# A change to a kernel

A Trainium2 kernel in raw Bass. Each change is traced through the code before it is run; then its result is given, and at the end why.

## The inputs

From the reference program:

~~~python
D_MODEL = 1024
BATCH = 1
SEQ = 512
DEPTH = 1
GDN_HEADS = 4
GDN_HEAD_DIM = 128
GDN_WIDTH = GDN_HEADS * GDN_HEAD_DIM
CONV_WIDTH = 4
CHUNK = 64
SWA_HEADS = 8
SWA_HEAD_DIM = 64
SWA_WIDTH = SWA_HEADS * SWA_HEAD_DIM
DILATED_CONFIGS = ((128, 1), (512, 4), (2048, 16))
BAND_BLOCK = 128
MIX_WIDTH = GDN_WIDTH + SWA_WIDTH
IN_SIZES = (3 * GDN_WIDTH, GDN_WIDTH, GDN_HEADS, GDN_HEADS, SWA_WIDTH, SWA_WIDTH, SWA_WIDTH)
IN_COLS = sum(IN_SIZES)
IN_SPLITS = tuple(int(c) for c in np.cumsum(IN_SIZES)[:-1])
D_FF = 2816
FFN_CONV_WIDTH = 3
RMS_EPS = 1e-6
L2_EPS = 1e-6
SSM_GROUP = 16
SSM_STATE = 64
SSM_WIDTH = D_MODEL // 2
SSM_GROUPS = SSM_WIDTH // SSM_GROUP
HEAD_DIM = 64
N_HEADS = D_MODEL // HEAD_DIM
N_KV = N_HEADS // 4
HPG = N_HEADS // N_KV
ATTN_WIDTH = N_HEADS * HEAD_DIM
KV_WIDTH = N_KV * HEAD_DIM
CMP_BLOCK = 32
CMP_STRIDE = 16
CMP_HIDDEN = 4 * HEAD_DIM
SLC_BLOCK = 64
SLC_TOPK = 16
WINDOW = 512
Q_CHUNK = 64
FORCED_SCORE = 1e4
N_GROUPS = 4
EPS = 1e-6
def setup_inputs(seed=0):
    out = dict(first_inputs(seed))
    for name, value in second_inputs(seed + 1).items():
        if name != "x":
            out[name + "_2"] = value
    return out
def setup_inputs(seed=0):
    import zlib
    import numpy as np
    out = dict(_drawn_inputs(seed))
    spreads = {}
    factors = {'ln1': 2.932,
     'gdn_norm': 5.278,
     'ln2': 3.687,
     'ada_b_2': 3.891,
     'norm1_g_2': 8.0,
     'ssm_lam_re_2': 8.0,
     'ssm_lam_im_2': 5.3,
     'ssm_log_dt_2': 5.835,
     'ssm_b_re_2': 7.019,
     'ssm_b_im_2': 7.405,
     'ssm_c_re_2': 8.0,
     'ssm_c_im_2': 7.351,
     'nsa_cmp_pos_2': 8.0,
     'norm2_g_2': 3.656,
     'moe_b_group_2': 8.0,
     'moe_b_expert_2': 8.0,
     'final_g_2': 2.786}
    for name, (base, spread) in spreads.items():
        noise = np.random.default_rng([zlib.crc32(name.encode()), seed]).standard_normal(out[name].shape)
        drawn = base * np.exp(spread * noise) if base else spread * noise
        out[name] = __import__('jax').numpy.asarray(drawn.astype(out[name].dtype))
    for name, factor in factors.items():
        out[name] = (out[name] * factor).astype(out[name].dtype)
    return out
~~~

## The kernel

This version passes the check below. Parts that the changes do not touch are left out, as marked.

~~~python
import math
from contextlib import ExitStack
from dataclasses import dataclass
import numpy as np
import concourse.bass as bass
from concourse import mybir
F32 = mybir.dt.float32
ALU = mybir.AluOpType
ACT = mybir.ActivationFunctionType
AX = mybir.AxisListType.X
NEG = -1e30
U32 = mybir.dt.uint32
F32R = mybir.dt.float32r
NSLOT = 4
NEXP = 32
NDYN = 16
NPAIR = NEXP // 2
# ... lines 18 to 24 left out
    at, n = {}, 0
    for name, *shape in items:
        w = int(np.prod(shape))
        at[name] = (n, shape)
# ... lines 29 to 76 left out
    def up(self, name, *key, by=1):
        self.n[name] = self.n.get(name, 0) + by
        self.value[(name, *key)] = self.n[name]
        return self.sem(name), by
    def at(self, name, *key):
        return self.sem(name), 1 if self.counted is None else self.counted[0][(name, *key)]
    def bank_now(self, *key):
        return self.ps[:, self.place[key], :]
    def bank(self, *key):
        return self.ps[:, 0 if self.counted is None else self.counted[1][key], :]
class Chain:
    def __init__(self, e, s, name):
        self.e, self.s, self.name = e, s, name
    def __call__(self, ins, *key):
        sem, by = self.s.up(self.name, *key)
        ins.then_inc(sem, by)
        self.e.wait_ge(sem, self.s.n[self.name])
# ... lines 94 to 97 left out
        self.held = set()
        self.next = {}
    def take(self, key, *until, hold=False, among=tuple(range(8))):
        turn = self.next.get(among, 0)
        while among[turn] in self.held:
            turn = (turn + 1) % len(among)
        b = among[turn]
        self.next[among] = (turn + 1) % len(among)
        for sig in self.out[b]:
            self.pe.wait_ge(*self.s.at(*sig))
        self.out[b] = until
        self.s.place[key] = b
        if hold:
            self.held.add(b)
        return self.ps[:, b, :]
    def drop(self, key):
        self.held.discard(self.s.place[key])
class Memory:
    def __init__(self, nc, ctx):
        self.nc, self.ctx, self.n = nc, ctx, 0
        self.A = ctx.enter_context(nc.sbuf_tensor("arena", [128, BASE], F32))
        self.PS = ctx.enter_context(nc.psum_tensor("banks", [128, 8, 512], F32))
        dram = lambda name, rows: nc.dram_tensor(name, (rows, 1024), F32, kind="Internal").ap()
        self.xs_d, self.xb_d, self.y_d = dram("xs_rows", 512), dram("x_rows", 512), dram("y_rows", 1024)
        self.ring = [self.at(SLOT * i, SLOT) for i in range(NSLOT)]
# ... lines 123 to 125 left out
        hx, units = self.upper(upper, "hx", [128, 2, 8, 512], F32R), self.upper(upper, "units", [128, 4, 2, 512], F32R)
        self.hx = {"in": hx}
        self.units = {"in": units}
# ... lines 129 to 158 left out
    def at(self, o, *shape):
        n = math.prod(shape)
        if o < BASE:
            assert o + n <= BASE, (o, n)
            ap = self.A[:, o:o + n]
        else:
            ap = self.plain[:, o - self.plain_at:o - self.plain_at + n]
        if len(shape) == 2:
            ap = ap.rearrange("p (a b) -> p a b", a=shape[0])
        elif len(shape) == 3:
            ap = ap.rearrange("p (a b c) -> p a b c", a=shape[0], b=shape[1])
        return ap
# ... lines 171 to 178 left out
    def common(self):
# ... lines 180 to 189 left out
        self.C = {n: part(self.col, COLS_AT, n) for n, *_ in COLS_ITEMS}
        self.ident, self.ones = self.K["ident"], self.K["ones"]
# ... lines 192 to 198 stand in the diff
        p = self.pbase
        self.yT = self.new(8, 512)
# ... lines 201 to 244 left out
    def ffn_views(self):
        self.top = p = self.pbase
        self.act = self.new(22, 512)
        self.x = self.new(4, 1024)
        self.xs1 = self.at(p + 4096, 4, 1024)
# ... lines 250 to 264 stand in the diff
        self.qT = self.attT = self.new(8, 512)
        self.nsa_more = [self.new(512) for _ in range(3)]
# ... lines 267 to 279 left out
        self.ng_tmp = self.at(p + 2048, 512)
# ... lines 281 to 311 left out
        self.t1, self.t2, self.sc = [self.at(p + 2048 + 512 * i, 512) for i in range(3)]
# ... lines 313 to 319 left out
        self.x4 = self.at(xo, 4, 1024)
# ... lines 321 to 327 left out
    def moe_views(self):
# ... lines 329 to 333 left out
        self.go, self.ge = new(4, 4), new(4, 4)
# ... lines 335 to 352 left out
        self.top = BASE
        self.gud = new(4096)
# ... lines 355 to 360 stand in the diff
        self.xTd = self.cst[:, c + 1024:c + 2048].rearrange("p (k n) -> p k n", k=8)
        self.sgbd = self.cst[:, c + 2048:c + 2304]
def flat2(ap):
    return [ap[:, 2 * i:2 * i + 2, :].rearrange("p a b -> p (a b)") for i in range(2)]
# ... lines 365 to 372 left out
H4 = [slice(128 * h, 128 * h + 128) for h in range(4)]
H64 = [slice(0, 64), slice(64, 128)]
def H128(i):
    return slice(128 * i, 128 * i + 128)
# ... lines 377 to 395 left out
class Plan:
    def __init__(self, m, I):
        self.chunks, self.ring, self.unit, self.step_of = {}, {}, {}, {}
# ... lines 399 to 403 left out
        for n in range(2):
            self.load(f"w_out{n}", I["w_out"][n], 1 + n)
        self.turn = 3
        for c in range(11):
# ... lines 408 to 418 stand in the diff
            self.load(f"cmp{kv}", I["cmp_w1"][kv])
        self.load("glu", I["glu"])
        self.load("ssm_wo", I["ssm_wo"])
# ... lines 422 to 434 left out
        for n in range(2):
            self.add(Chunk(f"w_out{n}", f"w_out{n}", w8(r(f"w_out{n}")), 8, "mid", True, m.yT))
        for c in range(11):
            self.add(Chunk(f"gu{c}", f"gu{c}", w8(r(f"gu{c}")), 8, "mid", False, lo="VG"))
        for n in range(2):
# ... lines 440 to 446 stand in the diff
        w = r("glu")[:, 0:2048].rearrange("p (k n) -> p k n", k=4)
        self.add(Chunk("glu", "glu", w, 4, "late", False, m.uT, (("merge_act", "gelu"),)))
        for c in range(2):
            self.add(Chunk(f"w2_{6 + c}", f"w2_{6 + c}", w8(r(f"w2_{6 + c}")), 8, "late", False))
# ... lines 451 to 459 left out
    def load(self, name, src, slot=None):
        if slot is None:
            slot = self.turn
            self.turn = (slot + 1) % NSLOT
        self.ring[name] = (slot, src)
    def units_of(self, part):
        return sum(p == part for p, _ in self.step_of)
    def add(self, c):
        c.acc = c.acc or c.name
        self.chunks[c.name] = c
# ... lines 470 to 474 left out
    def narrow(self, name, part):
        u = self.units_of(part)
        self.unit[name] = u
        self.step_of[part, u] = ("narrow", name)
# ... lines 479 to 512 left out
def act_program(nc, m, s, p, I):
    a, at, up = nc.scalar, s.at, s.up
    K, C = m.K, m.C
    func = a.activation
    def copy(dst, src, scale=1.0):
        return func(dst, src, ACT.Copy, scale=scale)
    def fence(i):
        a.drain().then_inc(*up("fence_act", i))
        a.wait_ge(*at("fence_pe", i))
        a.wait_ge(*at("fence_dve", i))
        a.wait_ge(*at("fence_pool", i))
    def rms(n, x, junk):
        for t in (0, 2):
            if n == "ln1":
                a.wait_ge(*at(f"x_in{t}"))
            if t:
                a.wait_ge(*at("norm_act", "sq", n, 0))
            func(junk, x[:, t, :], ACT.Square, accum_out=m.ss[:, t:t + 1]).then_inc(*up("norm_act", "sq", n, t))
        root(n, m.r4, m.rs_tmp[:, 0:4])
    def root(n, r, mean):
        a.wait_ge(*at("norm_dve", "mean", n))
        func(r, mean, ACT.Sqrt).then_inc(*up("norm_act", "root", n))
    def to_hx(n, part, scale, tmps):
        for f in range(8):
            hi = m.hx[part][:, 0, f, :]
            if tmps is None:
                a.wait_ge(*at("norm_pe", "xt", n, f))
                copy(hi, s.bank("hx", n, f), scale[:, f:f + 1]).then_inc(*up("norm_act", "hi", n, f))
            else:
                a.wait_ge(*at("norm_dve", "copied", n, f))
                copy(hi, tmps[f % 4]).then_inc(*up("norm_act", "hi", n, f))
    def hi_of(c, k, kind, src):
        u = p.unit[c.name, k, kind]
# ... lines 546 to 564 stand in the diff
            a.wait_ge(*at("gemm_pe", *p.step_of[part, u - 4]))
        copy(m.units[part][:, u % 4, 0, 0:8 * n], w.rearrange("p k n -> p (k n)")).then_inc(*up("gemm_act", "nhi", name))
    def item(name, i):
        c = p.chunks[name]
        b = s.bank(c.acc, i)
        if name in GU:
            f = 2 * int(name[2:]) + i % 2
            if i < 2:
                a.wait_ge(*at("gemm_pe", "step", name, c.kn - 1))
                if f >= 2:
                    a.wait_ge(*at("gemm_dve", "fconv", f - 2, 2))
                copy(m.fpad[f % 2][:, 2:514], b).then_inc(*up("gemm_act", "fpad", f))
# ... lines 577 to 602 left out
        elif name == "w2_2":
            dst = (m.kc2, m.vc2)[i // 2]
# ... lines 605 to 621 left out
    def attention(kind, np_, branches, P, T, st, dst):
        nu = 8 * np_
        for i in range(nu + 14):
            j = i - 3
            if 0 <= j < nu:
# ... lines 627 to 629 left out
                func(P[j % 6][:, 0:n], P[j % 6][:, 0:n], ACT.Exp, bias=st[:, 0, j:j + 1], scale=-1.0,
                     accum_out=st[:, 1, c:c + 1]).then_inc(*up(kind + "_act", "exp", j))
# ... lines 632 to 658 left out
    def ssm():
        for f in range(4):
            for step in range(28):
# ... lines 662 to 688 left out
                if step in (23, 25):
                    h = step // 2 - 11
                    a.wait_ge(*at("ssm_pe", "y", f, h))
                    copy(m.Yt[0:64, :, 4 * h:4 * h + 4, :].rearrange("p j g o -> p g j o"),
                         s.bank("ssm", "y", f, h)[0:64, :].rearrange("p (g j o) -> p g j o", g=4, j=8)
                         ).then_inc(*up("ssm_act", "y", f, h))
# ... lines 695 to 700 stand in the diff
    rms("ln1", m.x0, m.junk0[0])
    a.wait_ge(*at("dma_col"))
    to_hx("ln1", "in", C["ln1"], None)
    for c, name in enumerate(WIN):
# ... lines 705 to 714 left out
    ch = Chain(a, s, "gdn_act")
    def squares(t):
        for i in range(2):
            a.wait_ge(*at("gdn_dve", "qkv", t, i))
            for h in range(4):
                func(m.gjunk[8 * t + 4 * i + h], (m.qt, m.kt)[i][:, t, H4[h]], ACT.Square,
                     accum_out=g[:, 6 + i, 4 * t + h:4 * t + h + 1]).then_inc(*up("gdn_act", "sq", t, i, h))
# ... lines 722 to 728 left out
    ch(func(G3(11), G3(11), ACT.Exp, scale=-1.0))
# ... lines 730 to 740 left out
        for n, dst in enumerate((m.KT, m.BT, m.QT, m.DT)):
# ... lines 742 to 764 left out
    for c in range(8):
        t, rows = c // 2, H64[c % 2]
        a.wait_ge(*at("gdn_pe", "o", c))
        copy(m.O[rows, t, :], s.bank("gdn", "o", c)[rows, :]).then_inc(*up("gdn_act", "O", c))
        if c % 2:
            a.wait_ge(*at("gdn_act", "O", c))
            for h in range(4):
                func(m.Y[:, t, H4[h]], m.O[:, t, H4[h]], ACT.Square,
                     accum_out=g[:, 1, 4 * t + h:4 * t + h + 1]).then_inc(*up("gdn_act", "osq", t, h))
    root("go", g[:, 1, :], m.rs_tmp[:, 0:16])
    for f in (0, 2):
        a.wait_ge(*at("gdn_pe", "yT", f))
        copy(m.yT[:, f, :], s.bank("gdn", "yT", f), C["gdn"][:, 0:1]).then_inc(*up("gdn_act", "yT", f))
# ... lines 778 to 806 stand in the diff
         ACT.Sigmoid).then_inc(*up("gemm_act", "rows", "wng"))
    for i in range(4):
        item("w2_5", i)
    fence(13)
    a.dma_start(m.sb.rearrange("p a g i -> p (a g i)"), I["ssm_bc"]).then_inc(*up("dma_ssm", by=16))
# ... lines 812 to 886 left out
    for i in range(NPAIR):
# ... lines 888 to 892 left out
        if i % 2:
            a.wait_ge(*at("moe_pe", "gud", i))
            if d:
                a.wait_ge(*at("moe_pe", "aTd", d - 1))
# ... lines 897 to 903 left out
        rows_out("dn", i, out_of(i))
        if i % 2 == 0 and i:
# ... lines 906 to 921 stand in the diff
    tt, ts, stt = v.tensor_tensor, v.tensor_scalar, v.scalar_tensor_tensor
    SUB, ADD, MUL = ALU.subtract, ALU.add, ALU.mult
    RND, INV2PI = 12582912.0, 0.15915494309189535
    def fence(i):
        v.drain().then_inc(*up("fence_dve", i))
        v.wait_ge(*at("fence_pe", i))
        v.wait_ge(*at("fence_act", i))
        v.wait_ge(*at("fence_pool", i))
    def rms(n, x, junk):
        for t in (1, 3):
            if n == "ln1":
                v.wait_ge(*at(f"x_in{t}"))
            if t == 3:
                v.wait_ge(*at("norm_dve", "sq", n, 1))
            v.tensor_tensor_reduce(junk, x[:, t, :], x[:, t, :], 1.0, 0.0, MUL, ADD,
                                   m.ss[:, t:t + 1]).then_inc(*up("norm_dve", "sq", n, t))
        v.wait_ge(*at("norm_act", "sq", n, 2))
        rstd(n, m.r4, m.ss, 1024.0)
# ... lines 940 to 949 stand in the diff
        ch(tt(q, q, mean, MUL))
        ch(ts(q, q, -0.5, 1.5, MUL, ADD))
        ch(tt(r, r, q, MUL), "rstd", n)
    def scale_rows(n, dst, x):
        for t in (0, 2):
            ts(dst[:, t, :], x[:, t, :], m.r4[:, t:t + 1], None, MUL).then_inc(*up("norm_dve", "scaled", n, t))
    def to_hx(n, part, scale, bias, tmps):
        def lo(f):
            v.wait_ge(*at("norm_act", "hi", n, f))
            tt(m.hx[part][:, 1, f, :], tmps[f % 4], m.hx[part][:, 0, f, :].bitcast(F32),
               SUB).then_inc(*up("norm_dve", "lo", n, f))
        for f in range(8):
            b = s.bank("hx", n, f)
            if tmps is None:
                v.wait_ge(*at("norm_act", "hi", n, f))
                stt(m.hx[part][:, 1, f, :], b, scale[:, f:f + 1], m.hx[part][:, 0, f, :].bitcast(F32), MUL,
                    SUB).then_inc(*up("norm_dve", "lo", n, f))
            else:
                v.wait_ge(*at("norm_pe", "xt", n, f))
                if f >= 4 and f % 2:
                    v.wait_ge(*at("norm_pool", "lo", n, f - 4))
# ... lines 971 to 976 stand in the diff
        U = m.units[c.part]
        tt(U[:, u % 4, 1, :], src, U[:, u % 4, 0, :].bitcast(F32), SUB).then_inc(*up("gemm_dve", "lo", c.part, u))
    def gemm(name, before=None, between=None):
        c = p.chunks[name]
        for k in range(c.kn):
            if c.lo[k % 2] == "V":
# ... lines 983 to 989 stand in the diff
                between(k)
    def narrow(name, n, w, part, tmp):
        u = p.unit[name] % 4
        U = m.units[part]
        v.wait_ge(*at("gemm_act", "nhi", name))
        tt(U[:, u, 1, 0:8 * n], w.rearrange("p k n -> p (k n)"), U[:, u, 0, 0:8 * n].bitcast(F32),
           SUB).then_inc(*up("gemm_dve", "nlo", name))
        v.wait_ge(*at("gemm_pe", "narrow", name))
        v.tensor_copy(tmp[0:n, :], s.bank("narrow", name)[0:n, :]).then_inc(*up("gemm_dve", "narrow", name))
    def item(name, i):
# ... lines 1000 to 1032 left out
        elif name in ("w_in5", "w2_3"):
            dst, key = (m.kbT, "kb") if name == "w_in5" else (m.kTs, "kt2")
            v.wait_ge(*at(*done))
            v.tensor_copy(dst[:, i, :], b).then_inc(*up("gemm_dve", key, i))
        elif name.startswith(("w_out", "down")):
            n = int(c.acc[-1])
            x = m.x4 if name.startswith("w_out2") else m.x
            dst = x[:, i, n * 512:(n + 1) * 512]
# ... lines 1041 to 1049 left out
                v.tensor_copy(m.qT[:, f, :], b).then_inc(*up("gemm_dve", "q2", f))
        elif name == "w2_2":
            dst = (m.kc2, m.vc2)[i // 2]
# ... lines 1053 to 1059 left out
                v.tensor_copy(m.uT[:, i, :], b).then_inc(*up("gemm_dve", "u2", i))
# ... lines 1061 to 1098 left out
        ch = Chain(v, s, "swa_dve")
# ... lines 1100 to 1108 left out
        ch = Chain(v, s, "nsa_dve")
# ... lines 1110 to 1118 left out
        ch = Chain(v, s, "ssm_dve")
# ... lines 1120 to 1137 left out
        ch = Chain(v, s, "ssm_dve")
# ... lines 1139 to 1147 left out
        ch = Chain(v, s, "ssm_dve")
# ... lines 1149 to 1182 left out
        ch = Chain(v, s, "ssm_dve")
# ... lines 1184 to 1250 left out
        ins = v.memset(m.cpad[i][:, 0:3], 0.0)
# ... lines 1252 to 1254 left out
    for c, name in enumerate(WIN):
        def between(k):
            if c >= 3 and k in (0, 6):
                swa_table(2 * c - 6 + k // 6)
# ... lines 1259 to 1266 left out
    ch = Chain(v, s, "gdn_dve")
# ... lines 1268 to 1270 left out
        for i, dst in enumerate((m.qt, m.kt)):
# ... lines 1272 to 1283 left out
        ins = ts(m.gm[:, :, c, :], G3(1), K["blk"][:, 64 * c:64 * c + 1], None, MUL)
# ... lines 1285 to 1307 left out
        for n, (src, fi) in enumerate(((m.kt, 7), (m.kt, 8), (m.qt, 6))):
# ... lines 1309 to 1355 left out
    for f in (1, 3):
        v.wait_ge(*at("gdn_pe", "yT", f))
        ts(m.yT[:, f, :], s.bank("gdn", "yT", f), C["gdn"][:, 0:1], None, MUL).then_inc(*up("gdn_dve", "yT", f))
    fence(9)
# ... lines 1360 to 1372 stand in the diff
    v.wait_ge(*at("norm_dve", "fpads"))
    v.wait_ge(*at("ada_act"))
    def ada(c, ks):
        slot = p.ring[f"ada{c}"][0]
        ac, w = m.ada_acc[c % 2], w8(m.ring[slot])
        for k in ks:
            if k == 0:
                v.wait_ge(*at(f"ring{slot}", f"ada{c}"))
# ... lines 1381 to 1386 left out
            ins.then_inc(*up("gemm_dve", *(("ada", c) if k == 7 else ("ada_step", c, k))))
    def ada_add(c):
        v.wait_ge(*at("ada_pe", c))
        tt(m.mod[:, 4 * c:4 * c + 4], s.bank("ada", c)[:, 0:4], C["adab"][:, 4 * c:4 * c + 4],
           ADD).then_inc(*up("gemm_dve", "mod", c))
    for c, name in enumerate(GU):
        def between(k):
            if c and k >= 4:
# ... lines 1395 to 1430 stand in the diff
    fence(13)
    v.memset(m.kcT, 0.0).then_inc(*up("cmp_dve", "kc0"))
# ... lines 1433 to 1457 left out
    ch = Chain(v, s, "cmp_dve")
# ... lines 1459 to 1538 left out
    for i in range(NPAIR):
# ... lines 1540 to 1546 left out
        if i >= 2:
            v.wait_ge(*at("moe_pe", "dn", i - 2, 1))
# ... lines 1549 to 1555 left out
            rows_out("dnd", d - 1, more_of(d - 1))
    rows_out("dnd", NPAIR // 2 - 1, NBLK - 1)
# ... lines 1558 to 1573 stand in the diff
    SUB, ADD, MUL = ALU.subtract, ALU.add, ALU.mult
    RND = 12582912.0
    ch = Chain(v, s, "route")
    R = lambda i: m.rt[:, i, :]
    lg, go, ge, el, oh = m.lg, m.go, m.ge, m.el, m.oh
# ... lines 1579 to 1596 left out
    ch(stt(el, oh[0], NEG, el, MUL, ADD))
    first_max(el, 8, R(3), oh[1], m.mk)
    ch(tt(R(4), R(3), R(2), SUB), "esub")
    v.wait_ge(*at("route_act", "eexp"))
# ... lines 1601 to 1607 stand in the diff
        for t in range(4):
            ch(tt(mk2[k][:, t, :].rearrange("p (g e) -> p g e", g=4), bc(go[:, t, :].unsqueeze(2), 4, 8),
# ... lines 1610 to 1631 left out
        for src, dst in ((blk, bk), (pos, ik)):
# ... lines 1633 to 1668 left out
def pool_program(nc, m, s, p, I):
    g, at, up = nc.gpsimd, s.at, s.up
    K = m.K
    tt, ts = g.tensor_tensor, g.tensor_scalar
    SUB, ADD, MUL = ALU.subtract, ALU.add, ALU.mult
    def fence(i):
        g.drain().then_inc(*up("fence_pool", i))
        g.wait_ge(*at("fence_pe", i))
        g.wait_ge(*at("fence_act", i))
        g.wait_ge(*at("fence_dve", i))
    fill = Chain(g, s, "fill_pool")
    def scale_rows(n, dst, x):
        g.wait_ge(*at("norm_dve", "rstd", n))
        for t in (1, 3):
            ts(dst[:, t, :], x[:, t, :], m.r4[:, t:t + 1], None, MUL).then_inc(*up("norm_pool", "scaled", n, t))
    def to_hx(n, tmps):
        for f in range(1, 8, 2):
            g.wait_ge(*at("norm_act", "hi", n, f))
            tt(m.hx["mid"][:, 1, f, :], tmps[f % 4], m.hx["mid"][:, 0, f, :].bitcast(F32),
               SUB).then_inc(*up("norm_pool", "lo", n, f))
    def gemm(name):
        c = p.chunks[name]
        U = m.units[c.part]
        for k in range(1, c.kn, 2):
            u = p.unit[name, k, "w"]
            g.wait_ge(*at("gemm_act", "hi", c.part, u))
            tt(U[:, u % 4, 1, :], c.w[:, k, :], U[:, u % 4, 0, :].bitcast(F32),
               SUB).then_inc(*up("gemm_pool", "lo", c.part, u))
    def attention():
        for n in range(16):
            pr = n // 2
            dst = m.att[:, :, H128(pr)].rearrange("p t (a d) -> p t a d", a=2)
# ... lines 1701 to 1728 left out
                tt(hv(m.Kd[:, t, :]), hv(m.kt[:, t, :]), fac(10, t), MUL).then_inc(*up("gdn_pool", "Kd", t))
    for t in range(4):
# ... lines 1731 to 1744 stand in the diff
    fill(g.memset(m.T, 0.0), "T")
    fill(g.memset(m.Hb[:, :, 0:1], 0.0), "Hb")
    attention()
    fence(16)
    for c in range(2):
        for i in range(4):
            g.wait_ge(*at("gemm_dve", "ms", c, i))
            dst = m.mT[:, 4 * c + i, :]
            tt(dst, dst, m.tm1[i], ADD).then_inc(*up("gemm_pool", "mT", c, i))
# ... lines 1754 to 1758 left out
        ins = g.memset(ap, 0.0)
# ... lines 1760 to 1811 left out
ITEMS = {8: {2: (0,), 3: (1,), 4: (2,), 5: (3,)}, 6: {1: (0,), 2: (1,), 3: (2,), 4: (3,)}, 4: {1: (0,), 2: (1,), 3: (2, 3)}}
WIN = [f"w_in{c}" for c in range(7)]
GU = [f"gu{c}" for c in range(11)]
DOWN = [f"down{n}{i}" for n in range(2) for i in range(3)]
W2 = [f"w2_{c}" for c in range(6)]
MERGE = ["glu", "w2_6", "w2_8", "nsa_wo0", "ssm_wo0", "w2_7", "w2_9", "nsa_wo1", "ssm_wo1"]
def pe_program(nc, m, s, p):
    pe, at, up = nc.tensor, s.at, s.up
    K, C, ident, ones = m.K, m.C, m.ident, m.ones
    banks = Banks(pe, s, m.PS)
    take, drop = banks.take, banks.drop
    def tp(o, i, rows=128):
        return pe.transpose(o, i, ident[0:rows, 0:rows])
# ... lines 1825 to 1829 left out
    def fence(i):
        pe.drain().then_inc(*up("fence_pe", i))
        pe.wait_ge(*at("fence_act", i))
        pe.wait_ge(*at("fence_dve", i))
        pe.wait_ge(*at("fence_pool", i))
    def to_hx(n, src, biased):
        for f in range(8):
            b = take(("hx", n, f), ("norm_dve", "copied" if biased else "lo", n, f))
            if f == 0:
                pe.wait_ge(*at("norm_dve", "scaled", n, 2))
                pe.wait_ge(*at("norm_pool", "scaled", n, 3))
# ... lines 1841 to 1852 stand in the diff
            for i in range(4):
# ... lines 1854 to 1859 stand in the diff
            if c.act is None:
                wait_hx(hx[0], k, hx[1])
                ah, al = m.hx[hx[2]][:, 0, k, :], m.hx[hx[2]][:, 1, k, :]
            else:
                au = p.unit[name, k, "a"]
                pe.wait_ge(*at("gemm_dve", "lo", c.part, au))
# ... lines 1866 to 1876 left out
    def narrow(name, n, tmp, hx):
        U, u = m.units[p_part[name]], p.unit[name] % 4
        H = m.hx[hx[2]]
        hi, lo = U[:, u, 0, 0:8 * n], U[:, u, 1, 0:8 * n]
# ... lines 1881 to 1932 left out
        def bank(key, *until):
            return take(("ssm", *key), until, among=(7,))
# ... lines 1935 to 2092 left out
    for c in range(8):
        t, o = c // 2, 64 * (c % 2)
        rows = slice(o, o + 64)
        sc = [slice(128 * h + o, 128 * h + o + 64) for h in range(4)]
# ... lines 2097 to 2115 left out
    for f in range(4):
        b = take(("gdn", "yT", f), (("gdn_act", "gdn_dve")[f % 2], "yT", f))
        for t in range(4):
            if f == 0:
                pe.wait_ge(*at("gdn_dve", "on", t))
            ins = tp(b[:, H4[t]], m.O[:, t, H4[f]])
        ins.then_inc(*up("gdn_pe", "yT", f))
# ... lines 2123 to 2151 stand in the diff
        w = m.ring[slot].rearrange("p (k n) -> p k n", k=16)
        src = (m.kc2, m.vc2)[kv]
        pe.wait_ge(*at(f"ring{slot}", f"cmp{kv}"))
# ... lines 2155 to 2205 left out
        cmp_pv(t - 1)
    cmp_pv(3)
    fence(15)
# ... lines 2209 to 2215 stand in the diff
    fence(17)
    to_hx("n2", m.xs5, True)
# ... lines 2218 to 2224 left out
    group(b[:, 128:160], [(ones, m.mks[:, t, :]) for t in range(4)]).then_inc(*up("route_pe", "pos"))
# ... lines 2226 to 2247 left out
    def down(key, aT, w, i, n_out):
# ... lines 2249 to 2306 left out
def sp_program(nc, m, s, p, I, out):
    sp, at, up = nc.sync, s.at, s.up
    before = {}
    def fence(i):
        sp.wait_ge(*at("fence_pe", i))
        sp.wait_ge(*at("fence_act", i))
        sp.wait_ge(*at("fence_dve", i))
        sp.wait_ge(*at("fence_pool", i))
# ... lines 2315 to 2326 left out
    def load(name):
        slot, src = p.ring[name]
        if slot in before:
            read(before[slot])
        before[slot] = name
        sp.dma_start(m.ring[slot][:, 0:src.shape[-1]], src).then_inc(*up(f"ring{slot}", name, by=16))
# ... lines 2333 to 2376 left out
    def chunks(m, kt=None):
# ... lines 2378 to 2399 left out
    gu = np.concatenate([wg.reshape(1024, 11, 256), wu.reshape(1024, 11, 256)], 2).reshape(1024, 5632)
    wd = f("w_down")[0].reshape(22, 128, 2, 512)
    down = np.zeros((6, 128, 4096), np.float32)
    for n in range(2):
        for i, kn in enumerate((8, 8, 6)):
# ... lines 2405 to 2417 left out
        "ln1": tiles(f("ln1")[0]), "ln2": tiles(f("ln2")[0]), "n1": tiles(f("norm1_g_2")[0]),
        "n2": tiles(f("norm2_g_2")[0]), "cqkv": tiles(f("conv_qkv")[0]), "gdn": f("gdn_norm")[0][:, None],
# ... lines 2420 to 2455 left out
        I = {n[3:]: nc.dram_tensor(n, a.shape, F32, kind="ExternalInput").ap() for n, a in arrays.items()}
# ... lines 2457 to 2462 left out
~~~

## The check

Each version is built for the chip and then run in the instruction-level simulator with its race detector on. The run must end, and the outputs must be finite and agree with the reference within bounds. A version can fail by a data race, a semaphore race, a deadlock, NaN or inf, wrong values, a read of memory that it has not written, or a refusal by the build. The simulator fills memory that was never written with NaN and refuses most reads of bytes that still belong to an earlier tile. The race detector takes semaphore waits and drains, with what follows from them, as order. Queue order serves between TensorE's matmuls and transposes, except in the row-tile case below; on another engine it does not order a compute instruction's write after an earlier compute instruction's read, whatever the distance. It also counts as data races, when nothing orders them, two engines on one PSUM bank and 32-partition quadrant, reads included; two matmuls from different row tiles of one tiling mode into one bank and quadrant; and two Pool instructions in which different Q7 cores both read or both write the same 16 partitions, the cores being counted from each operand's start partition. A wait on an engine's compute instruction covers its earlier compute instructions. Most reads of SBUF or PSUM bytes last written under another tensor's name are refused, padding included.

## Change 1, to the kernel above

~~~diff
--- before.py
+++ after.py
@@ -192,7 +192,8 @@
         self.K["iota32"], self.K["iota16"] = self.K["iota"][:, 0:32], self.K["iota"][:, 0:16]
         self.rs_tmp = self.new(64)
         small = self.new(8)
-        self.ss, self.r4 = small[:, 0:4], small[:, 4:8]
+        self.ss, self.r4, self.r8 = small[:, 0:4], small[:, 4:8], small
+        self.sums = self.rs_tmp[:, 8:24].rearrange("p (h n) -> p h n", h=2)
         self.mod, self.cs, self.sc1, self.sc2 = self.new(48), self.new(8), self.new(8), self.new(8)
         self.pbase = self.top
     def project_views(self):
@@ -250,15 +251,16 @@
         self.fpad = [self.new(514) for _ in range(2)]
         self.facc = [self.new(512) for _ in range(2)]
         self.ada_acc = [self.new(512) for _ in range(2)]
-        self.lnf = self.act[:, 0:2, :].rearrange("p a b -> p (a b)")
-        self.junk2 = flat2(self.act[:, 8:16, :])
+        o = p + 15360
+        self.sqj, self.sqj2 = [self.at(o + 512 * i, 512) for i in range(2)], self.at(o + 2052, 512)
+        self.lnf = self.at(o + 1028, 1024)
+        self.xl = self.at(p, 4, 1024)
     def mix_views(self):
         p = self.pbase
         self.xo = xo = p + 4096
         self.o_grow = o_grow = xo + 4096
         self.o_att = o_att = o_grow + 1024
         self.grow = self.at(o_grow, 1024)
-        self.xs2 = self.at(p, 4, 1024)
         self.hx_tmp1 = [self.at(xo + 512 * i, 512) for i in range(4)]
         self.top = o_att
         self.att = self.new(4, 1024)
@@ -355,6 +357,7 @@
         self.dnd = [new(2048) for _ in range(2)]
         self.gx = [new(1024) for _ in range(2)]
         self.xT = [new(8, 128) for _ in range(2)]
+        self.fg = self.xT[0].rearrange("p k n -> p (k n)")
         c = CONST_AT["triU"][0]
         assert c + 2304 <= CONST_AT["valid"][0]
         self.gxd = self.cst[:, c:c + 1024]
@@ -408,11 +411,11 @@
             self.load(f"gu{c}", I["w_gu"][c])
             if c:
                 self.load(f"ada{c - 1}", I["ada"][c - 1])
-        for c in (10, 11):
-            self.load(f"ada{c}", I["ada"][c])
         for n in range(2):
             for i, kn in enumerate((8, 8, 6)):
                 self.load(f"down{n}{i}", I["w_down"][3 * n + i][:, 0:kn * 512])
+                if n == 0 and i:
+                    self.load(f"ada{9 + i}", I["ada"][9 + i])
         for c in range(6):
             self.load(f"w2_{c}", I["w_in2"][c])
         for kv in range(2):
@@ -440,7 +443,7 @@
             for i, kn in enumerate((8, 8, 6)):
                 w = r(f"down{n}{i}")[:, 0:kn * 512].rearrange("p (k n) -> p k n", k=kn)
                 self.add(Chunk(f"down{n}{i}", f"down{n}{i}", w, kn, "mid", True, m.act[:, 8 * i:8 * i + kn, :],
-                               (("gemm_dve", "act", 21),), i == 0, i == 2, f"down{n}"))
+                               (("gemm_dve", "act", 8 * i + kn - 1),), i == 0, i == 2, f"down{n}"))
         for c in range(6):
             self.add(Chunk(f"w2_{c}", f"w2_{c}", w8(r(f"w2_{c}")), 8, "mid", c == 4))
         self.narrow("wng", "mid")
@@ -546,19 +549,44 @@
         if u >= 4:
             a.wait_ge(*at("gemm_pe", *p.step_of[c.part, u - 4]))
         copy(m.units[c.part][:, u % 4, 0, :], src).then_inc(*up("gemm_act", "hi", c.part, u))
-    def gemm(name, before=None):
+    squared = []
+    def square(n, j, h, t, x):
+        if len(squared) > 1:
+            a.wait_ge(*at(*squared[-2]))
+        key = ("norm_act", "sq", n, j, h, t)
+        func(m.sqj[len(squared) % 2], x[:, t, 512 * h:512 * h + 512], ACT.Square,
+             accum_out=m.sums[:, h, 4 * j + t:4 * j + t + 1]).then_inc(*up(*key))
+        squared.append(key)
+    def begin(name):
         c = p.chunks[name]
-        slot = p.ring[c.load][0]
-        a.wait_ge(*at(f"ring{slot}", c.load))
+        a.wait_ge(*at(f"ring{p.ring[c.load][0]}", c.load))
         for sig in c.ready:
             a.wait_ge(*at(*sig))
+    def units(name, *ks):
+        c = p.chunks[name]
+        for k in ks:
+            hi_of(c, k, "w", c.w[:, k, :])
+    def first_gemm(name, n, dst, x, r, hx_hi):
+        units(name, 2)
+        a.wait_ge(*at("norm_dve", "rstd", n))
+        for t in (2, 3):
+            copy(dst[:, t, 0:512], x[:, t, 0:512], r[:, t:t + 1]).then_inc(*up("norm_act", "scaled", n, 0, t))
+        for f in range(8):
+            hx_hi(f)
+            if f + 3 < 8:
+                units(name, f + 3)
+    def gemm(name, before=None, between=None):
+        c = p.chunks[name]
+        begin(name)
         for k in range(c.kn):
             hi_of(c, k, "w", c.w[:, k, :])
             if c.act is not None:
                 hi_of(c, k, "a", c.act[:, k, :])
-            for i in ITEMS[c.kn].get(k, ()):
+            for i in ITEMS[6 if name == "down00" else c.kn].get(k, ()):
                 if before:
                     item(before, i)
+            if between:
+                between(k)
     def narrow(name, n, w, part):
         u = p.unit[name]
         if u >= 4:
@@ -695,6 +723,7 @@
     def row_of(key):
         a.wait_ge(*at("row_pe", key, 7))
         copy(m.grow[:, 0:512], s.bank("row", key, 0)).then_inc(*up("row_act", key, 0))
+    ones1 = m.ones[:, 0:1]
     x_v = I["x"].rearrange("(t p) d -> p t d", p=128)
     a.dma_start(m.cst, I["consts"]).then_inc(*up("dma_cst", by=16))
     a.dma_start(m.col, I["cols"]).then_inc(*up("dma_col", by=16))
@@ -778,29 +807,62 @@
     fence(9)
     a.dma_start(m.x, x_v).then_inc(*up("dma_x", by=16))
     gemm("w_out0")
-    gemm("w_out1", "w_out0")
-    a.wait_ge(*at("gemm_dve", "add", "w_out1", 3))
-    rms("ln2", m.x, m.xs1[:, 0, :])
-    to_hx("ln2", "mid", C["ln2"], None)
-    fence(10)
+    def between(k):
+        if 3 <= k < 7:
+            a.wait_ge(*at("gemm_dve", "add", "w_out0", k - 3))
+            square("ln2", 0, 0, k - 3, m.x)
+    gemm("w_out1", "w_out0", between)
+    begin("gu0")
+    units("gu0", 0, 1)
+    for t in range(4):
+        a.wait_ge(*at("gemm_dve", "add", "w_out1", t))
+        square("ln2", 0, 1, t, m.x)
+    root("ln2", m.r4, m.rs_tmp[:, 0:4])
+    def hx_hi(f):
+        a.wait_ge(*at("norm_pe", "xt", "ln2", f))
+        copy(m.hx["mid"][:, 0, f, :], s.bank("hx", "ln2", f), C["ln2"][:, f:f + 1]).then_inc(*up("norm_act", "hi", "ln2", f))
+    first_gemm("gu0", "ln2", m.xs1, m.x, m.r4, hx_hi)
     func(m.cs, C["c"], ACT.Silu).then_inc(*up("ada_act"))
     for c, name in enumerate(GU):
-        gemm(name, GU[c - 1] if c else None)
-    for i in range(4):
-        item("gu10", i)
-    for name in DOWN:
-        gemm(name)
-    a.wait_ge(*at("gemm_dve", "add", "down1", 3))
-    a.dma_start(m.lnf, I["lnf"]).then_inc(*up("dma_lnf", by=16))
-    rms("lnf", m.x, m.junk2[0])
-    fence(11)
-    a.dma_start(m.xb_d.rearrange("(t p) d -> p t d", p=128), m.x).then_inc(*up("dma_xb", by=16))
-    rms("n1", m.x, m.xs2[:, 0, :])
-    to_hx("n1", "mid", None, m.hx_tmp1)
-    fence(12)
-    a.wait_ge(*at("dma_xb"))
+        if c:
+            gemm(name, GU[c - 1])
+    for c, name in enumerate(DOWN):
+        def between(k):
+            if c == 4:
+                t, j = divmod(k, 2)
+                a.wait_ge(*(at("norm_dve", "xl", 0, t) if j else at("gemm_dve", "add", "down0", t)))
+                square("n1", j, 0, t, m.xl if j else m.x)
+        gemm(name, None if c else "gu10", between)
+        if c == 0:
+            a.wait_ge(*at("gemm_dve", "act", 21))
+            a.dma_start(m.lnf, I["lnf"]).then_inc(*up("dma_lnf", by=16))
+    func(m.rs_tmp[:, 63:64], ones1, ACT.Sqrt)
+    begin("w2_0")
+    units("w2_0", 0, 1)
+    for t in range(4):
+        if t < 3:
+            a.wait_ge(*at("gemm_dve", "add", "down1", t))
+            square("n1", 0, 1, t, m.x)
+        a.wait_ge(*at("norm_dve", "xl", 1, t))
+        square("n1", 1, 1, t, m.xl)
+    root("n1", m.r8, m.rs_tmp[:, 0:8])
+    def hx_hi(f):
+        a.wait_ge(*at("norm_dve", "copied", "n1", f))
+        copy(m.hx["mid"][:, 0, f, :], m.hx_tmp1[f % 4]).then_inc(*up("norm_act", "hi", "n1", f))
+    first_gemm("w2_0", "n1", m.x, m.xl, m.r8, hx_hi)
     for c, name in enumerate(W2):
-        gemm(name, W2[c - 1] if c else None)
+        def between(k):
+            if c == 1 and k in (0, 1, 6, 7):
+                t = k % 4 if k < 2 else k - 4
+                xt = m.xl[:, t, :]
+                copy(xt, xt, m.r4[:, t:t + 1]).then_inc(*up("norm_act", "xb", t))
+        if c:
+            gemm(name, W2[c - 1], between)
+        if c == 1:
+            a.wait_ge(*at("norm_act", "xb", 3))
+            a.dma_start(m.xb_d.rearrange("(t p) d -> p t d", p=128), m.xl).then_inc(*up("dma_xb", by=16))
+        if c == 4:
+            a.wait_ge(*at("dma_xb"))
     narrow("wng", 48, C["wng"], "mid")
     a.wait_ge(*at("gemm_pe", "rows", "wng"))
     func(m.gates.rearrange("p a b -> p (a b)"), s.bank("rows", "wng")[:, 0:192],
@@ -906,16 +968,20 @@
             rows_out("dnd", d - 1, more_of(d - 1))
     more_hidden(NPAIR // 2 - 1)
     rows_out("dnd", NPAIR // 2 - 1, NBLK - 1)
+    a.wait_ge(*at("moe_pe", "gu", NPAIR - 2))
+    a.dma_start(m.fg, I["fg"]).then_inc(*up("dma_fg", by=16))
     yr = m.y_d.rearrange("(t p k) d -> t p (k d)", p=128, k=2)
     for n in range(NBLK - 4, NBLK):
         a.wait_ge(*at(f"yo{n % 4}", n))
     a.wait_ge(*at("moe_pe", "gu", NPAIR - 1))
     for t in range(4):
         a.dma_start(m.ring[t][:, 0:2048], yr[t]).then_inc(*up(f"y_in{t}", by=16))
-    a.wait_ge(*at("fin_dve", "grow", 3))
-    a.dma_start(m.grow, I["fg"]).then_inc(*up("dma_fg", by=16))
-    a.wait_ge(*at("fin_dve", "x", 3))
-    rms("fg", m.x4, m.att[:, 0, :])
+    for t in range(4):
+        a.wait_ge(*at("fin_dve", "x", t))
+        if t:
+            a.wait_ge(*at("norm_act", "sq", "fg", t - 1))
+        func(m.att[:, 0, :], m.x4[:, t, :], ACT.Square, accum_out=m.ss[:, t:t + 1]).then_inc(*up("norm_act", "sq", "fg", t))
+    root("fg", m.r4, m.rs_tmp[:, 0:4])
 def dve_program(nc, m, s, p):
     v, at, up = nc.vector, s.at, s.up
     K, C, ident, ones = m.K, m.C, m.ident, m.ones
@@ -940,10 +1006,12 @@
     def rstd(n, r, ss, width):
         k = r.shape[-1]
         mean, q = m.rs_tmp[:, 0:k], m.rs_tmp[:, 32:32 + k]
-        ch = Chain(v, s, "norm_dve")
-        if n not in ("gqk", "go"):
+        if n in ("ln1", "n2"):
             v.wait_ge(*at("norm_dve", "sq", n, 3))
         ts(mean, ss, 1.0 / width, 1e-6, MUL, ADD).then_inc(*up("norm_dve", "mean", n))
+        newton(n, r, mean, q)
+    def newton(n, r, mean, q):
+        ch = Chain(v, s, "norm_dve")
         v.wait_ge(*at("norm_act", "root", n))
         ch(v.reciprocal(r, r))
         ch(tt(q, r, r, MUL))
@@ -971,6 +1039,15 @@
                 ts(tmps[f % 4], b, scale[:, f:f + 1], bias[:, f:f + 1], MUL, ADD).then_inc(*up("norm_dve", "copied", n, f))
                 if f % 2 == 0:
                     lo(f)
+    def scale_halves(n, dst, x, r):
+        for h, t in ((0, 0), (0, 1), (1, 0), (1, 1), (1, 2), (1, 3)):
+            q = slice(512 * h, 512 * h + 512)
+            ts(dst[:, t, q], x[:, t, q], r[:, t:t + 1], None, MUL).then_inc(*up("norm_dve", "scaled", n, h, t))
+    def units(name, *ks):
+        c = p.chunks[name]
+        for k in ks:
+            if k < 8 and c.lo[k % 2] == "V":
+                lo_of(c, k, "w", c.w[:, k, :])
     def lo_of(c, k, kind, src):
         u = p.unit[c.name, k, kind]
         v.wait_ge(*at("gemm_act", "hi", c.part, u))
@@ -983,7 +1060,7 @@
                 lo_of(c, k, "w", c.w[:, k, :])
             if c.act is not None:
                 lo_of(c, k, "a", c.act[:, k, :])
-            for i in ITEMS[c.kn].get(k, ()):
+            for i in ITEMS[6 if name == "down00" else c.kn].get(k, ()):
                 if before:
                     item(before, i)
             if between:
@@ -1360,13 +1437,20 @@
     gemm("w_out0")
     v.wait_ge(*at("dma_x"))
     gemm("w_out1", "w_out0")
+    units("gu0", 0, 1)
     for i in range(4):
         item("w_out1", i)
-    v.wait_ge(*at("gemm_dve", "add", "w_out1", 3))
-    rms("ln2", m.x, m.xs1[:, 1, :])
-    scale_rows("ln2", m.xs1, m.x)
-    to_hx("ln2", "mid", C["ln2"], None, None)
-    fence(10)
+    ch = Chain(v, s, "norm_dve")
+    v.wait_ge(*at("norm_act", "sq", "ln2", 0, 1, 3))
+    ch(tt(m.ss, m.sums[:, 0, 0:4], m.sums[:, 1, 0:4], ADD))
+    rstd("ln2", m.r4, m.ss, 1024.0)
+    scale_halves("ln2", m.xs1, m.x, m.r4)
+    for f in range(8):
+        v.wait_ge(*at("norm_act", "hi", "ln2", f))
+        H = m.hx["mid"]
+        stt(H[:, 1, f, :], s.bank("hx", "ln2", f), C["ln2"][:, f:f + 1], H[:, 0, f, :].bitcast(F32), MUL,
+            SUB).then_inc(*up("norm_dve", "lo", "ln2", f))
+        units("gu0", f + 2)
     for i in range(2):
         ins = v.memset(m.fpad[i][:, 0:2], 0.0)
     ins.then_inc(*up("norm_dve", "fpads"))
@@ -1395,36 +1479,64 @@
                 ada(c - 1, (2 * k - 8, 2 * k - 7))
             if k == 1 and c > 2:
                 ada_add(c - 3)
-        gemm(name, GU[c - 1] if c else None, between)
-    for i in range(4):
-        item("gu10", i)
-    ada_add(8)
-    ada(10, range(8))
-    ada(11, range(8))
-    for c in (9, 10, 11):
-        ada_add(c)
+        if c:
+            gemm(name, GU[c - 1], between)
+    def times_lnf(h, t):
+        q = slice(512 * h, 512 * h + 512)
+        v.wait_ge(*at("dma_lnf"))
+        v.wait_ge(*at("gemm_dve", "add", f"down{h}", t))
+        tt(m.xl[:, t, q], m.x[:, t, q], m.lnf[:, q], MUL).then_inc(*up("norm_dve", "xl", h, t))
     for c, name in enumerate(DOWN):
-        gemm(name, "down02" if c == 3 else None)
+        def between(k):
+            if c in (1, 3):
+                ada(10 + c // 2, (k,))
+            if k == 1 and c in (0, 1, 4, 5):
+                ada_add((8, 9, 0, 0, 10, 11)[c])
+            if c == 4 and k % 2 == 0:
+                times_lnf(0, k // 2)
+            if c == 5 and k == 6:
+                v.wait_ge(*at("gemm_dve", "mod", 11))
+                stt(m.sc1, m.mod[:, 8:16], 1.0, C["n1"], ADD, MUL)
+                stt(m.sc2, m.mod[:, 32:40], 1.0, C["n2"], ADD, MUL).then_inc(*up("norm_dve", "sc"))
+        gemm(name, {0: "gu10", 3: "down02"}.get(c), between)
+    units("w2_0", 0, 1)
     for i in range(4):
         item("down12", i)
-    v.wait_ge(*at("gemm_dve", "add", "down1", 3))
-    rms("lnf", m.x, m.junk2[1])
-    v.wait_ge(*at("dma_lnf"))
-    for t in range(4):
-        stt(m.x[:, t, :], m.x[:, t, :], m.r4[:, t:t + 1], m.lnf, MUL, MUL).then_inc(*up("norm_dve", "xb", t))
-    fence(11)
-    stt(m.sc1, m.mod[:, 8:16], 1.0, C["n1"], ADD, MUL)
-    stt(m.sc2, m.mod[:, 32:40], 1.0, C["n2"], ADD, MUL).then_inc(*up("norm_dve", "sc"))
-    v.wait_ge(*at("norm_dve", "sc"))
-    rms("n1", m.x, m.xs2[:, 1, :])
-    scale_rows("n1", m.xs2, m.x)
-    to_hx("n1", "mid", m.sc1, m.mod[:, 0:8], m.hx_tmp1)
-    fence(12)
-    v.wait_ge(*at("dma_xb"))
+        times_lnf(1, i)
+    v.tensor_tensor_reduce(m.sqj2, m.x[:, 3, 512:1024], m.x[:, 3, 512:1024], 1.0, 0.0, MUL, ADD,
+                           m.sums[:, 1, 3:4]).then_inc(*up("norm_dve", "sq", "n1"))
+    v.wait_ge(*at("norm_dve", "sq", "n1"))
+    v.wait_ge(*at("norm_act", "sq", "n1", 1, 1, 3))
+    ch = Chain(v, s, "norm_dve")
+    mean, q = m.rs_tmp[:, 0:8], m.rs_tmp[:, 32:40]
+    ch(tt(q, m.sums[:, 0], m.sums[:, 1], ADD))
+    ch(ts(q, q, 1.0 / 1024, None, MUL))
+    ch(ts(mean[:, 4:8], q[:, 0:4], 1e-6, None, ADD))
+    stt(mean[:, 0:4], mean[:, 4:8], 1e-6, q[:, 4:8], MUL, ADD).then_inc(*up("norm_dve", "mean", "n1"))
+    v.wait_ge(*at("norm_dve", "mean", "n1"))
+    newton("n1", m.r8, mean, q)
+    scale_halves("n1", m.x, m.xl, m.r8)
+    def copied(f):
+        if f < 8:
+            v.wait_ge(*at("norm_pe", "xt", "n1", f))
+            ts(m.hx_tmp1[f % 4], s.bank("hx", "n1", f), m.sc1[:, f:f + 1], m.mod[:, f:f + 1], MUL,
+               ADD).then_inc(*up("norm_dve", "copied", "n1", f))
+    copied(0)
+    copied(1)
+    for f in range(8):
+        v.wait_ge(*at("norm_act", "hi", "n1", f))
+        tt(m.hx["mid"][:, 1, f, :], m.hx_tmp1[f % 4], m.hx["mid"][:, 0, f, :].bitcast(F32),
+           SUB).then_inc(*up("norm_dve", "lo", "n1", f))
+        units("w2_0", f + 2)
+        copied(f + 2)
+    v.wait_ge(*at("gemm_pe", "step", "w2_0", 7))
     v.memset(m.kc2[64:128, :, 511:512], 0.0)
     v.memset(m.vc2[64:128, :, 511:512], 0.0).then_inc(*up("cmp_dve", "ends"))
     for c, name in enumerate(W2):
-        gemm(name, W2[c - 1] if c else None)
+        if c == 5:
+            v.wait_ge(*at("dma_xb"))
+        if c:
+            gemm(name, W2[c - 1])
     narrow("wng", 48, C["wng"], "mid", m.ng_tmp)
     for i in range(4):
         item("w2_5", i)
@@ -1558,16 +1670,16 @@
     ch = Chain(v, s, "fin_dve")
     R = lambda i: m.rt[:, i, :]
     for t in range(4):
-        yt = m.ring[t]
+        y1, y2 = m.ring[t][:, 0:1024], m.ring[t][:, 1024:2048]
         v.wait_ge(*at(f"y_in{t}"))
-        ch(ts(yt[:, 0:1024], yt[:, 0:1024], R(5)[:, t:t + 1], None, MUL))
-        ch(stt(yt[:, 0:1024], yt[:, 1024:2048], R(6)[:, t:t + 1], yt[:, 0:1024], MUL, ADD))
-        ch(tt(yt[:, 0:1024], yt[:, 0:1024], m.grow, MUL), "grow", t)
-        ch(tt(m.x4[:, t, :], m.x4[:, t, :], yt[:, 0:1024], ADD), "x", t)
-    rms("fg", m.x4, m.att[:, 1, :])
+        ch(stt(y1, y2, R(4)[:, t:t + 1], y1, MUL, ADD))
+        ch(stt(y1, y1, R(5)[:, t:t + 1], m.grow, MUL, MUL))
+        ch(tt(m.x4[:, t, :], m.x4[:, t, :], y1, ADD), "x", t)
+    v.wait_ge(*at("norm_act", "sq", "fg", 3))
+    rstd("fg", m.r4, m.ss, 1024.0)
     v.wait_ge(*at("dma_fg"))
     for t in range(4):
-        stt(m.x4[:, t, :], m.x4[:, t, :], m.r4[:, t:t + 1], m.grow, MUL, MUL).then_inc(*up("fin_dve", "out", t))
+        stt(m.x4[:, t, :], m.x4[:, t, :], m.r4[:, t:t + 1], m.fg, MUL, MUL).then_inc(*up("fin_dve", "out", t))
 def dve_route(v, m, s):
     at, up, K = s.at, s.up, m.K
     tt, ts, stt = v.tensor_tensor, v.tensor_scalar, v.scalar_tensor_tensor
@@ -1601,7 +1713,6 @@
     ch(ts(R(5), R(4), 1.0, None, ADD))
     ch(v.reciprocal(R(5), R(5)))
     ch(tt(R(5), R(5), R(1), MUL))
-    ch(tt(R(6), R(5), R(4), MUL))
     mk2, mks, pos, q_, blk = m.mk2, m.mks, m.pos, m.q_, m.blk
     cnt, nov, cum, ob, bk, ik = m.cnt, m.nov, m.cum, m.ob, m.bk, m.ik
     for k in range(2):
@@ -1731,14 +1842,8 @@
         g.wait_ge(*at("gdn_act", "osq", t, 3))
         tt(m.O[:, t, :], m.O[:, t, :], m.z[:, t, :], MUL).then_inc(*up("gdn_pool", "oz", t))
     fence(9)
-    scale_rows("ln2", m.xs1, m.x)
-    fence(10)
     for name in GU:
         gemm(name)
-    fence(11)
-    scale_rows("n1", m.xs2, m.x)
-    to_hx("n1", m.hx_tmp1)
-    fence(12)
     fence(13)
     fence(14)
     fence(15)
@@ -1841,12 +1946,29 @@
             for t in range(4):
                 ins = tp(b[:, t * 128:(t + 1) * 128], src[:, t, f * 128:(f + 1) * 128])
             ins.then_inc(*up("norm_pe", "xt", n, f))
+    def hx_tile(n, src, f, copied, among=tuple(range(8))):
+        if f == 0:
+            pe.wait_ge(*at("norm_dve", "scaled", n, 0, 1))
+            pe.wait_ge(*at("norm_act", "scaled", n, 0, 3))
+        if f == 4:
+            pe.wait_ge(*at("norm_dve", "scaled", n, 1, 3))
+        b = take(("hx", n, f), ("norm_dve", "copied" if copied else "lo", n, f), among=among)
+        for t in range(4):
+            ins = tp(b[:, H4[t]], src[:, t, H128(f)])
+        ins.then_inc(*up("norm_pe", "xt", n, f))
+    def first_gemm(name, n, src, copied):
+        hx_tile(n, src, 0, copied)
+        hx_tile(n, src, 1, copied)
+        def ahead(k):
+            if k + 2 < 8:
+                hx_tile(n, src, k + 2, copied, tuple(b for b in range(8) if b not in banks.held))
+        gemm(name, (n, False, "mid"), ahead)
     def wait_hx(n, k, biased):
         if biased and k % 2:
             pe.wait_ge(*at("norm_pool", "lo", n, k))
         else:
             pe.wait_ge(*at("norm_dve", "lo", n, k))
-    def gemm(name, hx=None):
+    def gemm(name, hx=None, ahead=None):
         c = p.chunks[name]
         U = m.units[c.part]
         if c.first:
@@ -1854,6 +1976,8 @@
                 take((c.acc, i), *p.eviction(c, i), hold=True)
         bs = [s.bank_now(c.acc, i) for i in range(4)]
         for k in range(c.kn):
+            if ahead:
+                ahead(k)
             wu = p.unit[name, k, "w"]
             wh, wl = U[:, wu % 4, 0, :], U[:, wu % 4, 1, :]
             pe.wait_ge(*at("gemm_pool" if c.lo[k % 2] == "G" else "gemm_dve", "lo", c.part, wu))
@@ -2123,29 +2247,28 @@
     fence(9)
     gemm("w_out0")
     gemm("w_out1")
-    to_hx("ln2", m.xs1, False)
-    fence(10)
-    def ada_sum(c):
-        b = take(("ada", c), ("gemm_dve", "mod", c))
+    def ada_sum(c, among=tuple(range(8))):
+        b = take(("ada", c), ("gemm_dve", "mod", c), among=among)
         pe.wait_ge(*at("gemm_dve", "ada", c))
         ac = m.ada_acc[c % 2]
         for i in range(4):
             ins = pe.matmul(b[:, i:i + 1], ac[:, H4[i]], ones[:, 0:1], start=True, stop=True)
         ins.then_inc(*up("ada_pe", c))
     for c, name in enumerate(GU):
-        gemm(name, ("ln2", False, "mid"))
+        if c:
+            gemm(name, ("ln2", False, "mid"))
+        else:
+            first_gemm(name, "ln2", m.xs1, False)
         if c > 1:
             ada_sum(c - 2)
-    for c in (9, 10, 11):
-        ada_sum(c)
-    for name in DOWN:
+    for c, name in enumerate(DOWN):
         gemm(name)
-    fence(11)
-    to_hx("n1", m.xs2, True)
-    fence(12)
-    for name in W2:
-        gemm(name, ("n1", True, "mid"))
-    narrow("wng", 48, m.ng_tmp, ("n1", True, "mid"))
+        if c in (0, 3, 4):
+            ada_sum((9, 0, 0, 10, 11)[c], tuple(b for b in range(8) if b not in banks.held))
+    first_gemm(W2[0], "n1", m.x, True)
+    for name in W2[1:]:
+        gemm(name, ("n1", False, "mid"))
+    narrow("wng", 48, m.ng_tmp, ("n1", False, "mid"))
     fence(13)
     for kv in range(2):
         slot = p.ring[f"cmp{kv}"][0]
@@ -2209,7 +2332,7 @@
     run(attention("nsa", nsa_pairs, 2, m.nsa_P, m.nsa_T, m.att, (0, 1, 2), (3, 4), (5, 6)), ssm())
     fence(16)
     for name in MERGE:
-        gemm(name, ("n1", True, "mid"))
+        gemm(name, ("n1", False, "mid"))
     row_of("g1", m.row_tmp1)
     gemm("w_out20")
     gemm("w_out21")
~~~

### Trace

1. Hunks in order.
- Common views: `r8` covers all 8 columns of `small`; `sums` is `rs_tmp[8:24]`.
- FFN views: `sqj` lies at `o`, `lnf` at `o+1028`, `sqj2` at `o+2052`, `xl` at `p`; `xs2` goes.
- MoE views: `fg` is `xT[0]`.
- Plan: ada10 and ada11 load among the down chunks, and down readiness is per tile.
- ACT: halved squares, `first_gemm`, `xb` copies, no fences 10 to 12, new tail.
- DVE: `newton`, `scale_halves`, `units`, ada work and `sc1`/`sc2` moved into `between`, new n1 block, new tail.
- Route: `R(6)` goes.
- Pool: the ln2 and n1 work goes.
- PE: `hx_tile` with `ahead`, `ada_sum` with `among`, unbiased n1 waits.

2. Scratch aliasing. `act` is 22*512 = 11264 words and `x` is 4096, so the next buffers start at p+15360. `fpad` takes 1028 words, `facc` 1024, then `ada_acc`. Therefore `sqj` is in `fpad`, `lnf` is exactly `facc`, and `sqj2` is `ada_acc[0]`. Does the lnf DMA hit live `facc`? ACT first waits for `("gemm_dve","act",21)`, the last gu10 item. Does `sqj2` hit data that PE still reads? DVE runs `ada_add(10)` in down11 at k=1, and it waits for `ada_pe` 10. Both orders hold.

3. Does `gu10` eviction deadlock with down00's bank takes? Let gu10 hold relative banks 0..3 and ada 8 bank 4. down00 then takes 5, 6, 7, 0. Bank 0 needs gu10 item 0. `ITEMS[6 if name == "down00" ...]` runs it at k=1, before ACT's k=2 copies wait on PE step 0. ACT's first four units depend only on gu10 steps. PE therefore gets bank 0. `ada_sum(8)` was issued before down00, so `ada_add(8)` at k=1 also completes.

4. Ring order: down01, ada10, down02, ada11, down10, down11, down12, w2_0. ada10 reuses gu10's slot and is consumed in down01. ada11 reuses down00's slot and is consumed in down10. w2_0 follows ada11 in that slot. No load waits on a later consumer. `ada(10+c//2,(k,))` runs for c=1 and c=3, both with kn=8, so all eight steps occur.

5. First gemm of gu0. PE transposes tiles 0 and 1, takes four banks, then `ahead(k)` issues tile k+2. ACT copies unit 2, then `hx_hi(0)`, unit 3, `hx_hi(1)`, unit 4. Unit 4 waits for gu0 step 0, which needs lo 0 and the k=0 weight pair. DVE makes lo 0 after hi 0. In the middle, tile 6 at `ahead(4)` waits only for an earlier lo. At the end, `f+3 < 8` and `k < 8` stop the extra units. No cycle appears. ACT and DVE both read the hx bank, but DVE waits for `hi` of f, and PE's next use waits for `lo`.

6. n1 temporaries. DVE's `copied(4)` writes `hx_tmp1[0]`, which ACT hi 0 and DVE lo 0 read. DVE has waited for hi 0. Its own earlier read needs more than queue position. `copied(4)` waits for transpose 4, which PE issues after steps 0 and 1, and step 0 waited for lo 0. The semaphore route covers it.

7. `xl` over act tiles 0..7. `times_lnf(0,t)` runs in down11 at k=2t, writing tile 2t. At k=0 DVE has waited for ACT's new hi units, which waited for down10 step 6, so those reads of tiles 0..6 are finished. The odd tiles follow down12. Ordered.

8. Formula. `q[0:4]` is M, the mean of x squared, and `q[4:8]` is the mean of (x*lnf) squared. The roots are of M+eps and of eps*(M+eps)+Q. That equals the two chained norms. `r4` later turns `xl` into xb, and `scale_halves` uses columns 0..3 of `r8`. The algebra is right.

9. Moved lines: who writes `m.sc1` before `copied(0)` reads `m.sc1[:, f:f + 1]`? The only printed writer is now
`if c == 5 and k == 6:` with `stt(m.sc1, m.mod[:, 8:16], 1.0, C["n1"], ADD, MUL)`.
DOWN is `f"down{n}{i}" for n in range(2) for i in range(3)`, so indices 0..5 are down00, down01, down02, down10, down11, down12. c=5 is down12. Its chunk comes from `for i, kn in enumerate((8, 8, 6))`, hence kn=6.

10. By hand, DVE's `gemm` is `for k in range(c.kn)`, ending in `between(k)`. For down12 the trips are k=0, 1 (`ada_add(11)`), 2, 3, 4, 5, then stop. k=6 never comes. At down11 k does reach 6, but c is 4 and only `times_lnf(0,3)` runs. `between` has no other caller in this loop, and `units("w2_0",0,1)` does not call it. Both `stt` instructions are therefore never emitted, together with the increment `("norm_dve","sc")`.

11. Could another write fill them? The removed block held the previous printed definitions, and `self.sc1`, `self.sc2` are fresh `new(8)` regions below `pbase`, outside the phase overlays. No printed line writes them elsewhere. No printed wait on `("norm_dve","sc")` remains, so neither a missing key nor a hang hides the omission. `copied(0)` uses `m.sc1[:, 0:1]` as its multiplier, which is unwritten SBUF filled with NaN. If the read went through, it would flow to `hx_tmp1`, `hx["mid"]` and w2_0. `sc2` is lost for n2 likewise.

12. Remaining places. The `xb` copies in w2_1 at k=0, 1, 6, 7 come after PE has consumed `scaled 1,3`, so overwriting `xl` is ordered. The placement of `kc2` and of the early W2 destinations against `xl` is left out. `fg` loads after `gu` of pair 14, the last even pair. The final combination needs `R(4)` intact; the later route lines are left out. ACT waits `fin_dve x t` before each square, and DVE waits for the last one.

13. Weighing: the unexecuted `k == 6` body is certain on every schedule, and everything before it closes on printed waits. The forecast is a read of never-written `sc1` at `copied(0)`. Its symptom is NaN, so a report as NaN is the close alternative, but the cause is the unwritten operand.

Verdict before the run: it reads memory that it has not written, or goes out of bounds (chance of passing: 3 in 100).

### Result

The version read memory that it had not written, or went out of bounds.

~~~text
RuntimeError: Attempt to read data for sbuf tensor arena (id: 6) accessed memory that's uninitialized
~~~

## Trying a fix

Steps 9 to 11 found this fault: the message's tensor `arena` holds `m.sc1`, first read in `copied(0)`. Its id 6 names that tensor, not a trip. `k == 6` lies beyond down12's last trip, 5, so that trip must emit both `stt` lines.

~~~diff
--- before.py
+++ after.py
@@ -1495,5 +1495,5 @@
             if c == 4 and k % 2 == 0:
                 times_lnf(0, k // 2)
-            if c == 5 and k == 6:
+            if c == 5 and k == 5:
                 v.wait_ge(*at("gemm_dve", "mod", 11))
                 stt(m.sc1, m.mod[:, 8:16], 1.0, C["n1"], ADD, MUL)
~~~

Trip 5 of down12 exists and follows `ada_add(11)` at k=1, so `mod` is complete and `sc1` and `sc2` are written. The later `norm_dve` waits also cover these writes before `copied(0)`. The added wait is on DVE's own earlier instruction, so it closes no cycle. The remaining risk is a second fault in the n1 block, the early W2 placement or the new tail, which the stop had hidden; the printed orders look closed. Chance of passing: 77 in 100.

The patched version passed the check.

The run confirms that the n1 scales are now written before use, and that no further fault stops the check; the patched version was not run on a chip. The patch cures the fault. Its place in the last trip keeps the moved work inside down12, adds no order beyond the change's own wait on `mod` 11, and gives up nothing of the change. The try says that the last trip must emit both lines. That is too strict: any trip of down12 from k=1 on, after `ada_add(11)`, or a place after the loop and before `copied(0)` with a DVE wait or an explicit drain between that covers these writes, would write them in time. No other printed step condition has the same slip.

## Why change 1 failed

A branch on a step index is emitted only if the loop of that very chunk reaches the index, and the chunk's `kn` sets that bound. Before the change both `stt` lines stood outside any callback, after `fence(11)`, and `v.wait_ge(*at("norm_dve", "sc"))` followed them. On a chip, not run, the missing instructions would leave stale bytes as the scale of `n1`, and of `n2` through `sc2`.

The trace in hindsight. The forecast before the run was right. Steps 9 to 11 decided it, and they hold. Step 1 is wrong in one detail: the down readiness is not per tile but per chunk, since `("gemm_dve", "act", 8 * i + kn - 1)` names the chunk's last tile, 7, 15 or 21. The forecast did not rest on it.

Step 12 left open the placement of `kc2` and of the early W2 destinations, and the later route lines, because they are not printed. The patched version keeps all of that and passes, which settles those doubts for the check only. Step 13's alternative is settled too: the checker refused the read itself before any NaN could be reported.

To carry over. When a definition is moved into a per-step callback, compare its step condition with the trip count of that exact chunk, since the last chunk here has 6 steps and not 8. Check also whether any wait remains that would expose the instruction never being emitted.
